# A change to a kernel

A Trainium2 kernel in Tile. Each change is traced through the code before it is run; then its result is given, and at the end why.

## The inputs

From the reference program:

~~~python
D_MODEL = 1024
BATCH = 1
SEQ = 512
DEPTH = 2
N_MIXERS = 3
GLA_HEADS = 4
GLA_DK = D_MODEL // 2 // GLA_HEADS
GLA_DV = D_MODEL // GLA_HEADS
GLA_RANK = 16
GLA_NORMALIZER = 16.0
GLA_CHUNK = 64
GLA_IN = 2 * GLA_HEADS * GLA_DK + 2 * GLA_HEADS * GLA_DV + GLA_RANK
GDN_HEADS = 8
GDN_DK = D_MODEL // GDN_HEADS
GDN_DV = D_MODEL // GDN_HEADS
GDN_CONV = 4
GDN_CHUNK = 64
GDN_CONV_CH = 2 * GDN_HEADS * GDN_DK + GDN_HEADS * GDN_DV
GDN_IN = GDN_CONV_CH + GDN_HEADS * GDN_DV + 2 * GDN_HEADS
SG_WIDTH = D_MODEL
SG_GROUPS = 8
SG_CHUNK = 128
D_FF = ((8 * D_MODEL // 3 + 127) // 128) * 128
FFN_CONV = 3
LN_EPS = 1e-5
RMS_EPS = 1e-6
ALPHA = (2 * DEPTH) ** 0.25
BETA = (8 * DEPTH) ** -0.25
N_GLA_LAYERS = len(range(0, DEPTH, N_MIXERS))
N_GDN_LAYERS = len(range(1, DEPTH, N_MIXERS))
N_SGU_LAYERS = len(range(2, DEPTH, N_MIXERS))
kernel_name = "hybrid_gla_gdn_sgu_convffn_deepnorm"
~~~

The reference program's inputs, by name, type and shape:

~~~text
x: float32 [1, 512, 1024]
gla_w_in: float32 [1, 1024, 3088]
gla_w_gk2: float32 [1, 16, 512]
gla_b_gk: float32 [1, 512]
gla_norm_w: float32 [1, 256]
gla_w_out: float32 [1, 1024, 1024]
gdn_w_in: float32 [1, 1024, 4112]
gdn_conv_w: float32 [1, 4, 3072]
gdn_a_log: float32 [1, 8]
gdn_dt_bias: float32 [1, 8]
gdn_norm_w: float32 [1, 128]
gdn_w_out: float32 [1, 1024, 1024]
sg_w_in: float32 [0, 1024, 2048]
sg_ln_g: float32 [0, 1024]
sg_ln_b: float32 [0, 1024]
sg_w_sp: float32 [0, 8, 128, 128]
sg_b_sp: float32 [0, 8, 128]
sg_w_out: float32 [0, 1024, 1024]
ffn_w_in: float32 [2, 1024, 5632]
ffn_conv_w: float32 [2, 3, 5632]
ffn_w_out: float32 [2, 2816, 1024]
ln_g: float32 [2, 2, 1024]
ln_b: float32 [2, 2, 1024]
~~~

## The kernel

This version passes the check below. Parts that the changes do not touch are left out, as marked.

~~~python
from contextlib import ExitStack
import concourse.bass as bass
import concourse.tile as tile
from concourse import mybir
from concourse.masks import make_identity
from concourse._compat import with_exitstack
F32 = mybir.dt.float32
F32R = mybir.dt.float32r
I32 = mybir.dt.int32
U8 = mybir.dt.uint8
AF = mybir.ActivationFunctionType
ALU = mybir.AluOpType
P = 128
D = 1024
S = 512
NTB = S // P
NC = D // P
DFF = 2816
NF = DFF // P
GH = 4
DH = 8
H0 = 32
ALPHA = 4.0 ** 0.25
FORMS = ("a11", "a22", "a12", "w1", "v2", "v3", "v4")
FOLD_ALL = {"b11": ("a11", 0), "t1": ("w1", 2), "t2": ("v2", 0), "b21": ("a12", 1), "t3": ("v3", 0), "b22": ("v4", 2),
            "t4": ("a22", 0)}
FOLD_NEW = {"b11": "b11", "t1": "b12", "t2": "b22", "b21": "b21", "t3": None, "b22": None, "t4": "b21"}
FOLD = [(n, FOLD_NEW[n], *FOLD_ALL[n]) for n in ("b11", "b21", "t1", "t2", "b22", "t3", "t4")]
LN_EPS = 1e-5
RMS_EPS = 1e-6
GLA_SCALE = 128.0 ** -0.5
GDN_SCALE = 128.0 ** -0.5
GROUPS = ((0, 8), (8, 16), (16, 22))
SLOTS = 45
FFN_SLOTS = 6
FOLDED = 6
AHEAD = 2
RAWB = 3
WB = 4
LOOKAHEAD = 2
TAIL = 4
HEADSTART = 4
INV_DELAY = 27.0
CONV_DELAY = 6.0
COLS_DELAY = 64.0
BASE_PACE = 1.8
RESID_DELAY = 24.0
def c4(t):
    return t.rearrange("p (c i) -> p c i", c=4)
def blk(i, n=P):
    return slice(i * n, i * n + n)
class Trunk:
    def __init__(self, ctx, tc):
# ... lines 54 to 57 left out
        ap = ec(tc.tile_pool(name="acts", bufs=1))
        self.xh = ap.tile([P, NC, S], F32R, name="xh", tag="xh")
        self.xl = ap.tile([P, NC, S], F32R, name="xl", tag="xl")
        self.wp = ec(tc.tile_pool(name="wts", bufs=WB))
        self.hp = ec(tc.tile_pool(name="resid", bufs=2 * NTB))
        self.rp = ec(tc.tile_pool(name="raws", bufs=RAWB))
        self.cp = ec(tc.tile_pool(name="const", bufs=1))
        self.sp = ec(tc.tile_pool(name="small", bufs=4))
        self.pp = ec(tc.tile_pool(name="ps", bufs=8, space=bass.MemoryType.PSUM))
        self.dp = ec(tc.tile_pool(name="scratch", bufs=1, space=bass.MemoryType.DRAM))
# ... lines 68 to 93 left out
        self.late = []
# ... lines 95 to 97 left out
    def uid(self, s):
        self.n += 1
        return f"{s}_{self.n}"
    def stage(self, name, slots):
        if self.mp is not None:
            self.mp.release()
        self.mp = self.tc.alloc_tile_pool(name=name, bufs=slots, reuse_waits="tile")
    def resets(self):
        self.reset = self.own([P, S], "reset")
        self.nc.vector.memset(self.reset, 1.0)
        self.nc.vector.memset(c4(self.reset)[:, :, 0:1], 0.0)
    def resid(self, s):
        return self.hp.tile([P, S], F32, name=self.uid(s), tag="h")
    def slot(self, s, dt=F32):
        return self.mp.tile([P, S], dt, name=self.uid(s), tag="slot")
    def room(self, s):
        return self.parts.pop(0) if self.parts else self.slot(s, F32R)
    def psum(self, s):
        return self.pp.tile([P, S], F32, name=self.uid(s), tag="bank")
    def small(self, shape, s, dt=F32, bufs=None):
        return self.sp.tile(shape, dt, name=self.uid(s), tag=s, bufs=bufs)
    def own(self, shape, s, dt=F32):
        return self.mp.tile(shape, dt, name=self.uid(s), tag=s, bufs=1)
    def keep(self, shape, s, dt=F32):
        return self.cp.tile(shape, dt, name=self.uid(s), tag=s)
    def spawn(self, gen, delay=0.0):
        self.tasks.append([self.clk + delay, gen])
    def set(self, name, delay=0.0):
        self.flags[name] = self.clk + delay
    def is_set(self, name):
        return name in self.flags and self.flags[name] <= self.clk
    def until(self, name):
        while not self.is_set(name):
            yield 0.4
    def pump(self):
        for t in list(self.tasks):
            if t[0] <= self.clk:
                try:
                    t[0] = self.clk + next(t[1])
                except StopIteration:
                    self.tasks.remove(t)
    def idle(self):
        self.clk = max(self.clk + 0.1, min(t[0] for t in self.tasks))
        self.pump()
    def wait(self, *names):
        while not all(self.is_set(x) for x in names):
            if not self.tasks:
                self.clk += 0.5
            else:
                self.idle()
    def drain(self):
        while self.tasks:
            self.idle()
    def mm(self, out, a, b, start=True, stop=True, joined=False):
        n = 1
        for d in b.shape[1:]:
            n *= d
        self.clk += n * (0.00045 if b.dtype == F32R else 0.00175)
        t = self.nc.tensor.matmul(out, a, b, start=start, stop=stop, skip_group_check=joined)
        if self.pin:
            self.tc.keep_in_program_order(t)
        if n == S:
            self.wide = t
        elif self.block is not None:
            self.behind(t, self.block)
            self.block = None
        return t
    def vec(self, cost, ready=0.0):
        self.dve = max(self.dve, self.clk + 0.2, ready) + cost
        return self.dve
    def tr(self, out, a, n=P):
        self.clk += 0.11
        t = self.nc.tensor.transpose(out, a, self.ident[:n, :n])
        if self.pin:
            self.tc.keep_in_program_order(t)
    def tr4(self, out, a):
        for j in range(4):
            self.tr(out[:, blk(j)], a[:, blk(j)])
    def mm4(self, out, a, b):
        for j in range(4):
            self.mm(out[:, blk(j)], a[:, blk(j)], b[:, blk(j)])
    def block_turn(self, apart):
        while self.clk < self.next_block:
            yield self.next_block - self.clk
        self.next_block = self.clk + apart
        self.block = self.wide
    def plan_fm(self, w, col):
        self.plan.append(("fm", w, col))
    def plan_tm(self, w, row, n, col, slots=False):
        self.plan.append(("tm", w, row, n, col, slots))
    def plan_rep(self, w, col):
        self.plan.append(("rep", w, col))
    def plan_pad(self, pieces):
        self.plan.append(("pad", pieces))
    def plan_out(self, w, row, n, tail=0):
        npair = (n + 1) // 2
        for hf in range(2):
            for cp in range(npair):
                self.plan_tm(w, row + 2 * cp * P, min(2, n - 2 * cp), hf * S, hf == 1 and cp >= npair - tail)
    def plan_fold(self, w, f0, f1):
        group = {"w": w, "f0": f0, "m": (f1 - f0) // 2}
        for name, quarter, _, _ in FOLD:
            for i in range(0, group["m"], 2):
                self.plan.append(("fold", group, name, quarter, i))
    @staticmethod
    def in_slots(item):
        return item[0] == "tm" and item[5]
    def issue(self, item):
# ... lines 206 to 210 left out
        raw = self.rp.tile([P, 1024], F32, name=self.uid("raw"), tag="raw")
# ... lines 212 to 242 left out
        wh = self.wp.tile([P, 1024], F32R, name=self.uid("wh"), tag="wh")
        wl = self.wp.tile([P, 1024], F32R, name=self.uid("wl"), tag="wl")
# ... lines 245 to 254 left out
    def issue_rep(self, w, col):
        nc = self.nc
        raw = self.rp.tile([P, 1024], F32, name=self.uid("raw"), tag="raw")
        r3 = raw[:, :P].rearrange("p (c f) -> p c f", c=NC)
        nc.sync.dma_start(r3, w[:, col:col + 16].rearrange("(c p) f -> p c f", p=P))
        self.held += 1
        wt = self.wp.tile([P, 1024], F32R, name=self.uid("wh"), tag="wh").rearrange("p (c f) -> p c f", c=NC)
        w5 = wt[:, :, :96].rearrange("p c (r t f) -> p c r t f", r=3, t=2)
        src = r3.unsqueeze(2).to_broadcast([P, NC, 3, 16])
        self.opening(nc.scalar.copy(w5[:, :, :, 0, :], src),
                     nc.vector.tensor_sub(w5[:, :, :, 1, :], src, w5[:, :, :, 0, :]))
        return wt
    def fold_load(self, group, quarter, i):
        w, m = group["w"], group["m"]
        n = min(2, m - i)
        if quarter == "b21":
            t = self.rp.tile([P, 1024], F32, name=self.uid("raw"), tag="raw")
        else:
            t = self.mp.tile([P, 1024], F32, name=self.uid(quarter), tag="folded", bufs=FOLDED)
        col = (int(quarter[2]) - 1) * S
        rows = w.rearrange("(c p) f -> p c f", p=P)
# ... lines 276 to 279 left out
    def issue_fold(self, group, name, quarter, i):
        nc = self.nc
        n = min(2, group["m"] - i)
        cols = slice(0, n * S)
# ... lines 284 to 290 left out
        wh = self.wp.tile([P, 1024], F32R, name=self.uid("wh"), tag="wh")
        wl = self.wp.tile([P, 1024], F32R, name=self.uid("wl"), tag="wl")
# ... lines 293 to 295 left out
    def prefetch(self):
        while self.issued < min(len(self.plan), self.taken + self.look):
            self.load_ahead(self.issued + 1)
            item = self.plan[self.issued]
            if self.held == WB and not self.in_slots(item):
                break
            self.ready.append(self.issue(item))
            self.issued += 1
        self.load_ahead(self.taken + self.look + AHEAD)
    def load_ahead(self, until):
        self.loaded = max(self.loaded, self.issued)
        while self.loaded < min(len(self.plan), until) and self.plan[self.loaded][0] == "fold":
            _, group, _, quarter, i = self.plan[self.loaded]
            if quarter:
                self.fold_load(group, quarter, i)
            self.loaded += 1
    def weight(self):
        self.taken += 1
        self.prefetch()
        return self.ready.pop(0)
    def spend(self):
        self.held -= 1
        self.prefetch()
    def fm_mms(self, ps, w, lo, hi, late=False):
        o = ps[:, lo:hi]
        if not isinstance(w, list):
# ... lines 322 to 370 left out
    def tm_terms(self, ps, ah, al, wh, wl, first, last, joined=False):
        self.mm(ps, ah, wh, first, False, joined)
        self.mm(ps, ah, wl, False, False, joined)
        self.mm(ps, al, wh, False, last, joined)
    def tm_half(self, a, n, tail, done, slots=False, pieces=1):
        npair = (n + 1) // 2
        ps = [[self.psum("tm") for _ in range(pieces if tb == NTB - 1 else 1)] for tb in range(NTB)]
        def terms(tb, cp, w, piece=None):
            for i in range(len(ps[tb])) if piece is None else (piece,):
                cols = blk(i, S // len(ps[tb]))
                for j in range(min(2, n - 2 * cp)):
                    c = 2 * cp + j
                    self.tm_terms(ps[tb][i][:, cols], *a(c, tb), *(t[:, cols] for t in w[j]), c == 0, c == n - 1)
            self.pump()
        for cp in range(npair - tail):
# ... lines 386 to 401 left out
    def x_tm(self, done):
        a = lambda c, tb: (self.xh[:, c, blk(tb)], self.xl[:, c, blk(tb)])
        self.tm_half(a, NC, 1, done)
    def out_proj(self, a, n, first, final, pieces=1):
        nc = self.nc
        self.st = [None] * NTB
        for hf in range(2):
            def done(tb, ps, piece=None, cols=slice(0, S), hf=hf):
                h, ps = self.h[tb][hf][:, cols], ps[:, cols]
                if first:
                    self.wait(("h", tb, hf))
# ... lines 413 to 430 left out
    def out_rows(self, a, n, final, pieces):
# ... lines 432 to 437 left out
        for tb in range(NTB):
            for hf in range(2):
# ... lines 440 to 446 left out
                for i in range(m):
                    cols = blk(i, S // m)
                    for c in range(n):
                        self.tm_terms(ps[i][:, cols], *a(c, tb), *(t[:, cols] for t in w[c]), c == 0, c == n - 1)
                        if c % 2:
                            self.pump()
                    h = self.h[tb][hf][:, cols]
                    nc.vector.tensor_add(h, h, ps[i][:, cols])
                    nc.vector.bn_stats(self.st[tb][:, hf + i, :], h)
                    self.vec(1.4, self.clk + 0.4)
# ... lines 457 to 459 left out
    def exp_ln_table(self):
        load = self.nc.scalar.preload_act_table_set("natural_log_exp_and_others")
        self.tc.keep_in_program_order(load)
        self.table(load)
    def behind(self, ins, other):
        self.tc.add_manual_dep(
            ins.ins, other.ins.name,
            mybir.DependencyInfo(mybir.DependencyClass.NoSync, mybir.DependencyReason.DATA), reason="order")
    def table(self, ins):
        if self.tabled is not None:
            self.behind(ins, self.tabled)
        self.tabled = ins
    def split_out(self, dst_h, dst_l, src):
        return self.nc.scalar.copy(dst_h, src), self.nc.vector.tensor_sub(dst_l, src, dst_h)
    def opening(self, *parts):
        if self.first is not None:
            for ins, other in zip(parts, self.first):
                self.behind(ins, other)
        self.first = parts
    def rsqrt(self, y, x, n):
        nc = self.nc
        t = self.small([P, n], f"rs_t{n}", bufs=2)
        yi = y.bitcast(I32)
        nc.vector.tensor_single_scalar(yi, x.bitcast(I32), 1, op=ALU.logical_shift_right)
        nc.vector.tensor_scalar(yi, yi, -1.0, float(0x5F3759DF), op0=ALU.mult, op1=ALU.add)
        nc.vector.tensor_scalar_mul(x, x, -0.5)
        for _ in range(3):
            nc.vector.tensor_mul(t, y, x)
            nc.vector.tensor_mul(t, t, y)
            nc.vector.scalar_tensor_tensor(y, t, 1.5, y, ALU.add, ALU.mult)
    def columns(self, specs):
        loads = []
        for i, (rows, n, dst) in enumerate(specs):
            if i % 4 == 0:
                t = self.slot("rows")
            r = t[:, blk(i % 4)]
            self.nc.gpsimd.dma_start(r[:n, :], rows)
            loads.append((r, n, dst))
        yield 4.0 + len(specs)
        ps, at = self.psum("cols"), 0
        for r, n, dst in loads:
            self.tr(ps[:, at:at + n], r[:n, :], n)
# ... lines 502 to 506 left out
    def x_part(self, tb, hf):
        ps = self.psum("xT")
        self.tr4(ps, self.h[tb][hf])
        xs = (slice(None), slice(4 * hf, 4 * hf + 4), blk(tb))
        parts = self.split_out(self.xh[xs], self.xl[xs], c4(ps))
        if hf:
            self.set(("x", tb))
        return parts
    def load_x(self, x):
        nc = self.nc
        self.h = [[self.resid("h") for _ in range(2)] for _ in range(NTB)]
        def load(tb, hf):
            nc.sync.dma_start(self.h[tb][hf], x[blk(tb), blk(hf, S)])
            self.set(("h", tb, hf))
# ... lines 521 to 524 left out
        self.look = 0
        self.tc.keep_in_program_order(nc.scalar.copy(self.warm, self.one))
        ps = self.psum("warm")
        for _ in range(2):
# ... lines 529 to 541 left out
        def between():
            self.opening(*self.x_part(1, 1))
            self.look = 1
            self.prefetch()
            for tb in range(2, NTB):
                for hf in range(2):
                    load(tb, hf)
            self.look = LOOKAHEAD
        self.between = between
        def second():
            for tb in range(2, NTB):
                for hf in range(2):
                    self.last = self.x_part(tb, hf)
                yield 1.2
            for t, row in self.late:
                nc.gpsimd.tensor_copy(t[:, :1], self.xl[:, NC - 1, S - 1:].bitcast(F32))
                nc.gpsimd.dma_start(t, row.partition_broadcast(P))
        self.spawn(second(), 7.0)
    def ln_consts(self, g, b):
        self.lg, self.lb = self.keep([P, 4 * NC], "lg"), self.keep([P, 4 * NC], "lb")
        self.keep([P, 24], "pad")
        self.specs = [(w.rearrange("i j (c p) -> (i j c) p", p=P), 4 * NC, t)
                      for w, t in ((g, self.lg), (b, self.lb))]
    def ln_begin(self, li, g, b):
        self.li = li
        self.gb = None
        self.gb_rows = (g, b)
        for tb in range(NTB):
            self.flags.pop(("x", tb), None)
    def ln_gb(self, room=None):
        if self.gb is None:
            self.gb = []
            for src in self.gb_rows:
                for hf in range(2):
                    t = room.pop(0) if room else self.slot("gb")
                    self.nc.sync.dma_start(t, src[blk(hf, S)].partition_broadcast(P))
                    self.gb.append(t)
        return self.gb
    def sqrt_table(self):
        load = self.nc.scalar.preload_act_table_set("sqrt_and_others")
        self.tc.keep_in_program_order(load)
        self.table(load)
# ... lines 584 to 599 left out
    def ln(self, tb, spill=False):
# ... lines 601 to 611 left out
        for hf in range(2):
# ... lines 613 to 615 left out
            for j in range(4):
                c = li * NC + 4 * hf + j
                nc.scalar.activation(xf[:, blk(j)], ps[:, blk(j)], AF.Identity,
                                     bias=self.lb[:, c:c + 1], scale=self.lg[:, c:c + 1])
            xs = (slice(None), slice(4 * hf, 4 * hf + 4), blk(tb))
            if hf == 0:
                nc.vector.tensor_copy(self.xh[xs], c4(xf))
                self.vec(0.42, self.clk + 1.8)
            else:
                nc.scalar.copy(self.xh[xs], c4(xf))
            nc.vector.tensor_sub(self.xl[xs], c4(xf), self.xh[xs])
            ready = self.vec(0.7, self.clk + (2.6 if hf else 0.0))
        self.set(("x", tb), max(0.1, ready - self.clk))
        yield 0.0
        if spill:
            for hf in range(2):
                nc.gpsimd.dma_start(self.hd[blk(tb), blk(hf, S)], h[hf])
            self.h[tb] = None
            return
# ... lines 635 to 638 left out
        for hf in range(2):
            nc.gpsimd.tensor_mul(h[hf], h[hf], gb[hf])
            nc.gpsimd.tensor_add(h[hf], h[hf], gb[2 + hf])
            self.set(("h", tb, hf))
            yield 5.0
    def ln_out(self, tb, out):
        nc = self.nc
        gb, h = self.ln_gb(), self.h[tb]
        def center(mv):
            for hf in range(2):
                nc.vector.scalar_tensor_tensor(h[hf], h[hf], mv[:, 0:1], gb[hf], ALU.subtract, ALU.mult)
        mv, rs = self.ln_stats(tb, center)
        for hf in range(2):
            m = 2 if tb == 1 and hf else 1
            for i in range(m):
                cols = blk(i, S // m)
                nc.vector.scalar_tensor_tensor(h[hf][:, cols], h[hf][:, cols], rs, gb[2 + hf][:, cols],
                                               ALU.mult, ALU.add)
                (nc.sync, nc.scalar)[i].dma_start(out[blk(tb), hf * S + cols.start:hf * S + cols.stop],
                                                  h[hf][:, cols])
        yield 0.0
    def unspill(self, gb_rows):
# ... lines 661 to 663 left out
        for hf in range(2):
            for tb in range(NTB):
                t = self.resid("h")
                nc.gpsimd.dma_start(t, self.hd[blk(tb), blk(hf, S)])
                self.h[tb][hf] = t
            for i in range(2):
                nc.gpsimd.dma_start(gb[2 * i + hf], gb_rows[i][blk(hf, S)].partition_broadcast(P))
        def affine():
            for hf in range(2):
                for tb in range(NTB):
                    t = self.h[tb][hf]
                    nc.vector.tensor_mul(t, t, gb[hf])
                    nc.vector.tensor_add(t, t, gb[2 + hf])
                    self.set(("h", tb, hf))
                    yield 1.8
        self.spawn(affine(), 9.0)
    def ffn_plan(self, w_in, w_out):
        for f0, f1 in GROUPS:
            for f in range(f0, f1):
                self.plan_fm(w_in, f * P)
                self.plan_fm(w_in, DFF + f * P)
            if f1 < NF:
                self.plan_fold(w_out, f0, f1)
            else:
                for hf in range(2):
                    for f in range(f0, f1, 2):
                        self.plan_tm(w_out, f * P, min(2, f1 - f), hf * S, True)
    def ffn_consts(self, conv_w):
        cw = self.keep([P, 6 * NF], "ffn_cw" + str(len(self.specs)))
        rows = conv_w.rearrange("k (b p) -> (k b) p", p=P)
        n = 4 * NF
        self.specs += [(rows[:n], n, cw[:, :n]), (rows[n:], 2 * NF, cw[:, n:])]
        return cw
    def ffn_conv(self, ps, cw, b, a):
        nc = self.nc
        tap = lambda k: cw[:, k * 2 * NF + b:k * 2 * NF + b + 1]
        nc.scalar.activation(a, ps, AF.Identity, scale=tap(2))
        for d in (1, 2):
            nc.vector.scalar_tensor_tensor(a[:, d:], ps[:, :S - d], tap(2 - d), a[:, d:], ALU.mult, ALU.add)
        return a
    def ffn(self, cw, li, g, b, final, out=False):
        nc = self.nc
        self.stage(f"ffn{li}", FFN_SLOTS)
        fine = lambda: tuple(self.mp.tile([P, 1792], F32R, name=self.uid(n), tag=n, bufs=4) for n in ("fh", "fl"))
        for gi, (f0, f1) in enumerate(GROUPS):
            act, items, forms = {}, [], []
            last = gi == len(GROUPS) - 1
            if last:
                self.parts = [t[:, blk(i, S)] for _ in range(4) for t in fine() for i in range(3)]
                for _ in range(FOLDED):
                    t = self.mp.tile([P, 1024], F32, name=self.uid("b"), tag="folded", bufs=FOLDED)
                    self.parts += [t[:, blk(i, S)].bitcast(F32R) for i in range(2)]
            for f in range(f0, f1):
                def gate(ps, f=f):
                    a = self.ffn_conv(ps, cw, f, self.slot("conv"))
                    nc.scalar.activation(a, a, AF.Gelu)
                    act[f] = a
                def up(ps, f=f, f1=f1):
                    odd = (f - f0) % 2
                    if not odd:
                        t = self.mp.tile([P, 2048], F32, name=self.uid("form"), tag="form", bufs=2)
# ... lines 725 to 742 left out
                def plain(ps, f=f, f1=f1):
                    u = self.ffn_conv(ps, cw, NF + f, self.slot("conv"))
                    nc.vector.tensor_mul(u, u, act.pop(f))
                    t = self.room("gh"), self.room("gl")
                    self.split_out(*t, u)
                    forms.append(t)
                    if f == f1 - 3:
                        self.look = 5
                items += [gate, plain if last else up]
            self.fm_items(items)
            if last:
                self.drain()
                self.ln_begin(li, g, b)
                if out:
                    t = self.mp.tile([P, 2048], F32, name=self.uid("form"), tag="form", bufs=2)
# ... lines 758 to 763 left out
    def folded(self, forms, first):
# ... lines 765 to 784 left out
        for name, _, form, at in FOLD:
            f = FORMS.index(form) * 256
            for i in range(0, m, 2):
                w = self.weight()
                n = min(2, m - i)
                for r in range(2):
                    ps = banks[at][r]
                    for j in range(n):
                        _, fh, fl = forms[i + j]
                        cols = slice(f + r * P, f + r * P + P)
                        begin = name == uses[at][0] and i + j == 0
                        end = i + j == m - 1
                        self.tm_terms(ps, fh[:, cols], fl[:, cols], *w[j], begin, end, True)
                    if i + 2 >= m:
                        update(name, r, ps)
# ... lines 800 to 802 left out
    def split_y(self, y, hf, sg):
        for tb in range(NTB):
            ps = self.psum("yT")
            self.tr4(ps, sg[tb][hf])
            y[tb][hf] = t = self.slot("yh", F32R), self.slot("yl", F32R)
            self.split_out(*t, ps)
            self.set(("y", tb, hf), 1.5)
    def gates(self, nw, width, sg):
        nc = self.nc
        r = S // width
        for hf in range(2):
            def done(tb, ps, hf=hf):
                t = self.slot("sg")
                nc.scalar.activation(t, ps, AF.Silu)
                t3 = t.rearrange("p (r d) -> p r d", r=r)
                nc.vector.tensor_mul(t3, t3, nw.unsqueeze(1).to_broadcast([P, r, width]))
                sg[tb][hf] = t
                self.set(("sg", tb, hf), 2.0)
            self.x_tm(done)
    def gla_plan(self, w_in, w_out):
        for hd in range(GH):
            self.plan_fm(w_in, hd * P)
            self.plan_fm(w_in, 512 + hd * P)
            if hd == 0:
                self.plan_rep(w_in, 3072)
        for base in (1024, 2048):
            for hf in range(2):
                for cp in range(NC // 2):
                    self.plan_tm(w_in, 2 * cp * P, 2, base + hf * S)
        self.plan_out(w_out, 0, NC, TAIL)
    def gla_consts(self, w_gk2, b_gk, norm_w):
        nc = self.nc
        self.gk2 = self.own([96, S], "gk2", F32R)
        def factor():
            raw = self.slot("gk")
            nc.gpsimd.tensor_copy(raw[:, :1], self.xl[:, NC - 1, 255:256].bitcast(F32))
            for i in range(6):
                nc.gpsimd.dma_start(raw[16 * i:16 * i + 16, :], w_gk2)
            yield 8.0
            yield from self.until(("x", NTB - 1))
            self.behind(nc.scalar.copy(self.gk2, raw[:96, :]), self.last[0])
            self.behind(nc.vector.tensor_sub(self.gk2[32:64, :], raw[32:64, :], self.gk2[32:64, :]), self.last[1])
        self.spawn(factor(), 3.0)
        self.gla_nw = self.own([P, 256], "gla_nw")
        self.late.append((self.gla_nw, norm_w))
        mk = self.slot("maskf")
        nc.gpsimd.memset(mk, 1.0)
        m3 = c4(mk)
        nc.gpsimd.affine_select(m3, m3, pattern=[[0, 4], [1, P]], compare_op=ALU.is_ge, fill=0.0,
                                base=0, channel_multiplier=-1)
        nc.gpsimd.memset(m3[0:64, :, 64:128], 0.0)
        self.gla_mask = self.own([P, S], "gla_mask", U8)
        nc.gpsimd.tensor_copy(self.gla_mask, mk)
        self.b_gk = self.own([P, 4], "gla_b")
        self.spawn(self.columns([(b_gk.rearrange("(n p) -> n p", p=P), 4, self.b_gk)]), 12.0)
    def gla(self, li, g, b):
        nc = self.nc
        self.flags = {f: t for f, t in self.flags.items() if f[0] in ("x", "h")}
        q, k, prep = [None] * GH, [None] * GH, [None] * GH
        lr = self.slot("lr", F32R)
        sct = []
        for i in range(2):
            t = self.slot("sc")
            nc.gpsimd.memset(t, 0.0)
            sct.append(t)
        def lr_done(ps):
            self.exp_ln_table()
            nc.scalar.copy(lr[:96, :], ps[:96, :])
            nc.vector.tensor_sub(lr[64:96, :], ps[64:96, :], lr[64:96, :])
            for hd in range(GH):
                self.spawn(prepare(hd), 4.0 + 6.0 * hd)
        def qk_done(ps, hd, which):
            t = self.slot("qk")
            if which == 0:
                nc.scalar.mul(t, ps, GLA_SCALE)
                q[hd] = t
            else:
                nc.scalar.copy(t, ps)
                k[hd] = t
                self.set(("qk", hd), 1.0)
        def prepare(hd):
            ps = self.psum("z")
            self.mm(ps, self.gk2[:, blk(hd)], lr[:96, :])
            z, na = self.slot("z"), self.slot("na")
            nc.scalar.activation(z, ps, AF.Identity, bias=self.b_gk[:, hd:hd + 1])
            nc.vector.scalar_tensor_tensor(na, z, -1.0, z, ALU.mult, ALU.min)
            nc.scalar.activation(na, na, AF.Exp)
            nc.scalar.activation(na, na, AF.Ln, bias=self.one)
            yield 2.0
            nc.vector.scalar_tensor_tensor(z, z, 0.0, na, ALU.min, ALU.subtract)
            bc = self.slot("bc")
            nc.vector.tensor_tensor_scan(bc, self.reset, z, 0.0, ALU.mult, ALU.add)
            b8 = bc.rearrange("p (c i) -> p c i", c=8)
            b4 = c4(bc)
            sc = 1.0 / 16.0
            e2 = self.slot("e2")
# ... lines 899 to 902 left out
            nc.scalar.activation(e2, e2, AF.Exp, scale=-sc)
            yield 2.0
            e4 = self.slot("e4")
            nc.vector.tensor_sub(c4(e4), b4[:, :, 127:128].to_broadcast([P, 4, P]), b4)
            nc.scalar.activation(e4, e4, AF.Exp, scale=sc)
            e5 = self.slot("e5")
            e54 = c4(e5)
            be = b4[:, :, 63:64].to_broadcast([P, 4, 64])
            nc.vector.tensor_sub(e54[:, :, 0:64], be, b4[:, :, 0:64])
            nc.vector.tensor_sub(e54[:, :, 64:128], b4[:, :, 64:128], be)
            nc.scalar.activation(e5, e5, AF.Exp, scale=sc)
            nc.scalar.activation(bc, bc, AF.Exp, scale=sc)
            dec = self.small([P, 4], "dec")
            yield from self.until(("qk", hd))
            nc.vector.tensor_copy(dec, b4[:, :, 127])
            nc.vector.tensor_mul(e1, e1, q[hd])
            nc.vector.tensor_mul(e2, e2, k[hd])
            yield 2.0
            nc.vector.tensor_mul(e4, e4, k[hd])
            nc.vector.tensor_mul(e54[:, :, 0:64], e54[:, :, 0:64], c4(k[hd])[:, :, 0:64])
            nc.vector.tensor_mul(e54[:, :, 64:128], e54[:, :, 64:128], c4(q[hd])[:, :, 64:128])
            yield 2.0
            nc.vector.tensor_mul(bc, bc, q[hd])
            prep[hd] = (e1, e2, bc, e4, e5, dec)
            q[hd] = k[hd] = None
            self.set(("prep", hd), 2.0)
        items = []
        for hd in range(GH):
            for which in range(2):
                items.append(lambda ps, hd=hd, which=which: qk_done(ps, hd, which))
        items.insert(2, lr_done)
        self.fm_items(items)
        self.pin = False
        v = [[None, None] for _ in range(NTB)]
        ss = self.own([P, GH, 4], "gla_ss")
        rr = self.own([P, GH, 4], "gla_rr")
        o = [None] * GH
        sg = [[None, None] for _ in range(NTB)]
        y = [[None, None] for _ in range(NTB)]
        def core(hd):
            yield from self.until(("prep", hd))
            if hd > 0:
                yield from self.until(("scores", hd - 1))
            qe, ke, qd, kd, cx, dec = prep[hd]
            pa = self.psum("sa")
            self.mm4(pa, ke, qe)
            scr = sct[hd % 2]
            if hd > 1:
                yield from self.until(("core", hd - 2))
            nc.vector.copy_predicated(scr, self.gla_mask, pa)
            px = self.psum("sx")
            for ck in range(4):
                late = slice(ck * P + 64, ck * P + P)
                self.mm(px[:64, late], cx[:, ck * P:ck * P + 64], cx[:, late])
            nc.scalar.copy(c4(scr)[:64, :, 64:128], c4(px)[:64, :, 64:128])
            pk = self.psum("kt")
            self.tr4(pk, kd)
            kt = self.slot("kt")
            nc.scalar.copy(kt, pk)
            self.set(("scores", hd))
            yield 2.0
            vh, v0 = hd // 2, (hd % 2) * 256
            yield from self.until(("v", 3, vh))
            if hd > 0:
                yield from self.until(("outs", hd - 1))
            vv = [v[ck][vh][:, v0:v0 + 256] for ck in range(4)]
            st, o[hd] = ([self.slot(s), self.slot(s)] for s in ("state", "o"))
            half = lambda t, ck: t[ck // 2][:, blk(ck % 2, 256)]
            pd = [self.psum("ds") for _ in range(2)]
            for ck in range(3):
                self.mm(half(pd, ck), kt[:, blk(ck)], vv[ck])
            for ck in range(3):
                if ck == 0:
                    nc.vector.tensor_copy(half(st, ck), half(pd, ck))
                else:
                    nc.vector.scalar_tensor_tensor(half(st, ck), half(st, ck - 1), dec[:, ck:ck + 1], half(pd, ck),
                                                   ALU.mult, ALU.add)
            yield 1.2
            self.set(("outs", hd))
            po = [self.psum("o") for _ in range(2)]
            for ck in range(4):
                self.mm(half(po, ck), scr[:, blk(ck)], vv[ck], True, ck == 0)
                if ck > 0:
                    self.mm(half(po, ck), qd[:, blk(ck)], half(st, ck - 1), False, True)
            for i in range(2):
                nc.scalar.copy(o[hd][i], po[i])
            for ck in range(4):
                nc.scalar.activation(half(po, ck), half(po, ck), AF.Square, accum_out=ss[:, hd, ck:ck + 1])
            yield 1.0
            prep[hd] = None
            x = self.small([P, 4], "gla_x")
            nc.vector.tensor_scalar(x, ss[:, hd, :], 1.0 / 256.0, RMS_EPS, op0=ALU.mult, op1=ALU.add)
            self.rsqrt(rr[:, hd, :], x, 4)
            self.set(("core", hd), 1.0)
        def finish(hf):
            for tb in range(NTB):
                yield from self.until(("sg", tb, hf))
            for hd in (2 * hf, 2 * hf + 1):
                yield from self.until(("core", hd))
            for tb in range(NTB):
# ... lines 1003 to 1011 left out
        for hf in range(2):
            def v_done(tb, ps, hf=hf):
                v[tb][hf] = t = self.slot("v")
                nc.scalar.copy(t, ps)
                self.set(("v", tb, hf), 2.4)
            self.x_tm(v_done)
# ... lines 1018 to 1021 left out
    def mixer_out(self, y, li, g, b, final=None):
        self.ln_begin(li, g, b)
        def a(c, tb):
            hf = c // 4
            self.wait(("y", tb, hf))
            return tuple(t[:, blk(c % 4)] for t in y[tb][hf])
        self.out_proj(a, NC, True, self.ln)
    def gdn_plan(self, w_in, w_out):
        for hd in range(DH):
            if hd == HEADSTART:
                self.plan_pad([(w_in, 4096, 8, 0), (w_in, 4104, 8, H0)])
            self.plan_fm(w_in, 1024 + hd * P)
        for base in (2048, 0):
            for hd in range(DH):
                self.plan_fm(w_in, base + hd * P)
        for hf in range(2):
            for cp in range(NC // 2):
                self.plan_tm(w_in, 2 * cp * P, 2, 3072 + hf * S)
        self.plan_out(w_out, 0, NC, TAIL)
    def gdn_consts(self, conv_w, a_log, dt_bias, norm_w):
        nc = self.nc
        self.gdn_cw = self.keep([P, 96], "gdn_cw")
        self.specs.append((conv_w.rearrange("k (b p) -> (k b) p", p=P), 96, self.gdn_cw))
        self.gdn_nw = self.keep([P, P], "gdn_nw")
        self.late.append((self.gdn_nw, norm_w))
        self.gdn_al = self.keep([P, 2], "gdn_al")
        nc.gpsimd.dma_start(self.gdn_al[H0:H0 + 8, 0:1], a_log.unsqueeze(1))
        nc.gpsimd.dma_start(self.gdn_al[H0:H0 + 8, 1:2], dt_bias.unsqueeze(1))
    def gdn_conv(self, ps, b, a):
        nc = self.nc
        tap = lambda k: self.gdn_cw[:, k * 24 + b:k * 24 + b + 1]
        nc.scalar.activation(a, ps, AF.Identity, scale=tap(3))
        for d in (1, 2, 3):
            self.conv = nc.vector.scalar_tensor_tensor(a[:, d:], ps[:, :S - d], tap(3 - d), a[:, d:],
                                                       ALU.mult, ALU.add)
        self.table(nc.scalar.activation(a, a, AF.Silu))
        return a
    def gdn(self, li, g, b):
# ... lines 1060 to 1062 left out
        self.resets()
        hs = slice(H0, H0 + 8)
        al = self.gdn_al
        spilled = self.gb_rows
# ... lines 1067 to 1074 left out
        ba = self.slot("ba")
        nc.gpsimd.memset(ba[:64, :], 0.0)
        def ba_done(ps):
            self.exp_ln_table()
# ... lines 1079 to 1088 left out
            nc.vector.tensor_tensor_scan(ba[hs, :], self.reset[hs, :], z[hs, :], 0.0, ALU.mult, ALU.add)
            nc.gpsimd.dma_start(self.drow, ba[hs, :])
            self.spawn(decays(), 12.0)
        def decays():
            for hd in range(DH):
                pj[hd] = dt = self.slot("dt")
                nc.gpsimd.dma_start(dt, self.drow[hd].partition_broadcast(P))
            ps = self.psum("bat")
            for ck in range(4):
# ... lines 1098 to 1110 left out
            for hd in range(DH):
                dt = pj[hd]
                self.table(nc.scalar.activation(dt, dt, AF.Exp))
                nc.vector.tensor_copy(ebl[:, hd, :], c4(dt)[:, :, 127])
                self.set(("dt", hd), 0.6 * hd + 1.0)
            self.table(nc.scalar.activation(eb, bh, AF.Exp))
# ... lines 1117 to 1119 left out
        def squares(which, hd):
            for i in (hd, hd + 1):
                pt = self.psum("qkT")
                self.tr4(pt, (q, k)[which][i])
                for ck in range(4):
                    nc.scalar.activation(pt[:, blk(ck)], pt[:, blk(ck)], AF.Square,
                                         accum_out=ssq[:, which, i, ck:ck + 1])
                self.set(("ssq", which, i))
        def k_done(ps, hd):
            k[hd] = self.gdn_conv(ps, 8 + hd, self.resid("conv"))
            if hd % 2:
                self.spawn(k_task(hd - 1), CONV_DELAY)
                self.spawn(k_task(hd), CONV_DELAY)
        def q_done(ps, hd):
            q[hd] = self.gdn_conv(ps, hd, self.slot("conv"))
            if hd % 2:
                self.spawn(q_task(hd - 1), CONV_DELAY)
        def k_task(hd):
# ... lines 1138 to 1146 left out
            pg = self.psum("pg")
            self.mm4(pg, t, t)
            am[hd] = a = self.slot("am")
            for ck in range(4):
                nc.vector.scalar_tensor_tensor(a[:, blk(ck)], pg[:, blk(ck)], bn[:, hd, ck:ck + 1],
                                               pj[hd][:, blk(ck)], ALU.mult, ALU.mult)
            for qq in range(4):
                r = blk(qq, 32)
                u = hd // 4 * 64 + qq * 16 + hd % 4 * 4
                (nc.gpsimd, nc.sync)[qq % 2].dma_start(self.dblk[u:u + 4].rearrange("c j i -> j c i"), c4(a)[r, :, r])
            self.set(("am", hd), 2.0)
        def q_task(hd):
            squares(0, hd)
            for i in (hd, hd + 1):
                yield from self.until(("am", i))
            for i in (hd, hd + 1):
                pq = self.psum("pq")
                self.mm4(pq, k[i], q[i])
                nc.vector.tensor_mul(pj[i], pj[i], pq)
                nc.gpsimd.affine_select(c4(pj[i]), c4(pj[i]), pattern=[[0, 4], [1, P]], compare_op=ALU.is_ge,
                                        fill=0.0, base=0, channel_multiplier=-1)
                self.set(("pj", i), 2.0)
        tt = self.mp.tile([P, 2 * S], F32, name=self.uid("tt"), tag="tt", bufs=1)
        m2 = self.mp.tile([P, 2 * S], F32, name=self.uid("m2"), tag="m2", bufs=1)
        t3 = tt.rearrange("p (i c) -> p i c", i=32)
        m3 = m2.rearrange("p (j i) -> p j i", j=32)
        nc.gpsimd.memset(tt, 0.0)
        nc.gpsimd.memset(tt[:, 0:1024:33], 1.0)
        def base():
            for hd in range(DH):
# ... lines 1177 to 1180 left out
            tmp = self.mp.tile([P, 256], F32, name=self.uid("tmp"), tag="tmp", bufs=1)
            for j in range(31):
                n, m = 31 - j, j + 1
                tv = tmp[:, :n * m].rearrange("p (i c) -> p i c", i=n)
                nc.vector.tensor_tensor(tv, m3[:, j, j + 1:].unsqueeze(2).to_broadcast([P, n, m]),
                                        t3[:, j, :m].unsqueeze(1).to_broadcast([P, n, m]), ALU.mult)
                nc.vector.tensor_add(t3[:, j + 1:, :m], t3[:, j + 1:, :m], tv)
# ... lines 1188 to 1192 left out
            for pair in range(4):
                t = self.slot("T")
                t8 = t.rearrange("p (u i) -> p u i", u=8)
                nc.gpsimd.memset(t8[:32, :, 32:], 0.0)
                for hd in (2 * pair, 2 * pair + 1):
                    rm[hd] = self.slot("rm")
                    nc.gpsimd.memset(rm[hd], 0.0)
                for qq in range(4):
                    rw = blk(qq, 32)
# ... lines 1202 to 1205 left out
                    for i in range(2):
                        (nc.sync, nc.gpsimd)[qq % 2].dma_start(
                            c4(rm[2 * pair + i])[rw, :, rw],
                            self.dinv[u + 4 * i:u + 4 * i + 4].rearrange("c j i -> j c i"))
                self.spawn(inverse(pair, t8), INV_DELAY)
                yield 4.5
        def inverse(pair, t8):
            heads = [(i, 2 * pair + i, ck, 4 * i + ck) for i in range(2) for ck in range(4)]
            a, r = ([c4(t[2 * pair + i]) for i in range(2)] for t in (am, rm))
            yield from self.block_turn(1.8)
            vs = self.slot("V")
            low, up = slice(0, 32), slice(32, 64)
            pv = [self.psum("V") for _ in range(2)]
            for i, hd, ck, u in heads:
                for n, o in enumerate((0, 64)):
                    m = slice(o + 32, o + 64)
                    self.mm(pv[n][m, blk(u, 32)], a[i][o:o + 32, ck, m], t8[o:o + 32, u, low])
            nc.scalar.copy(vs[up, :256], pv[0][up, :256])
            nc.vector.tensor_copy(vs[96:, :256], pv[1][96:, :256])
            yield 2.4
            yield from self.block_turn(3.0)
            pr = [self.psum("R") for _ in range(2)]
            for i, hd, ck, u in heads:
                self.mm(pr[0][up, blk(u, 32)], r[i][up, ck, up], vs[up, blk(u, 32)])
                for n, o in ((1, 64), (0, 0)):
                    m = slice(o + 32, o + 64)
                    self.mm(pr[n][o:o + 32, blk(u, 32)], vs[m, blk(u, 32)], r[i][m, ck, m])
            nc.scalar.copy(t8[up, :, low], pr[0][up, :256].rearrange("p (u i) -> p u i", u=8))
            for n, o in enumerate((0, 64)):
                for i in range(2):
# ... lines 1236 to 1240 left out
            for i, hd, ck, u in heads:
                self.mm(pv[64:, blk(u, 64)], a[i][:64, ck, 64:], t8[:64, u, :])
            nc.scalar.copy(vs[64:, :], pv[64:, :])
            yield 2.4
            yield from self.block_turn(1.8)
            pr = self.psum("R")
            for i, hd, ck, u in heads:
                self.mm(pr[:64, blk(u, 64)], vs[64:, blk(u, 64)], r[i][64:, ck, 64:])
            for i in range(2):
                nc.vector.tensor_copy(r[i][:64, :, 64:], pr[:64, blk(i, 256)].rearrange("p (c i) -> p c i", c=4))
# ... lines 1251 to 1255 left out
        def v_done(ps, hd):
            vc[hd % 2] = self.gdn_conv(ps, 16 + hd, self.slot("conv"))
            if hd % 2:
                self.spawn(v_task(list(vc), hd - 1), 2 * CONV_DELAY)
        def norms(which, to):
            for hd in range(DH):
                yield from self.until(("ssq", which, hd))
            yield 2.0
            x = self.small([P, 32], "gd_x")
            nc.vector.tensor_scalar_add(x, ssq[:, which].rearrange("p h c -> p (h c)"), RMS_EPS)
            y = to.rearrange("p h c -> p (h c)")
            self.rsqrt(y, x, 32)
            if which:
                nc.vector.scalar_tensor_tensor(y, x, -2.0, y, ALU.mult, ALU.mult)
            self.set(("norms", which), 3.0)
# ... lines 1271 to 1288 left out
        def chain(g):
# ... lines 1290 to 1296 left out
            for ck in range(4):
                sl, one = blk(ck), slice(ck, ck + 1)
                vv = yy = v[g][ck]
                if ck > 0:
                    ps = self.psum("ks")
                    for w, hd in heads:
                        self.mm(ps[:, w], k[hd][:, sl], s[:, w])
                    yy = self.slot("yy")
                    for w, hd in heads:
# ... lines 1306 to 1309 left out
                for w, hd in heads:
                    self.mm(ps[:, w], rm[hd][:, sl], yy[:, w])
                vn = self.slot("vn")
                for w, hd in heads:
# ... lines 1314 to 1321 left out
                if ck > 0:
                    ps = self.psum("qs")
                    for w, hd in heads:
                        self.mm(ps[:, w], q[hd][:, sl], s[:, w])
                    for w, hd in heads:
                        nc.vector.tensor_scalar_mul(vv[:, w], ps[:, w], eb[:, hd, one])
                yield 1.4
                if ck < 3:
                    ps = self.psum("s")
                    for w, hd in heads:
                        self.mm(ps[:, w], kd[:, w], vn[:, w])
                    if ck == 0:
                        nc.vector.tensor_copy(s, ps)
# ... lines 1335 to 1339 left out
                for w, hd in heads:
                    self.mm(ps[:, w], pj[hd][:, sl], vn[:, w])
                if ck == 0:
                    nc.vector.tensor_copy(vv, ps)
# ... lines 1344 to 1350 left out
            yield from self.until(("norms", 0))
            hs4 = slice(4 * g, 4 * g + 4)
            x = self.small([P, 16], "gd_x2")
            rs = self.small([P, 16], "gd_rs2")
# ... lines 1355 to 1362 left out
        def finish(hf):
            for tb in range(NTB):
                yield from self.until(("sg", tb, hf))
            yield from self.until(("r2", hf))
            for tb in range(NTB):
                t = sg[tb][hf]
                for hd in range(4 * hf, 4 * hf + 4):
                    w = blk(hd % 4)
                    nc.vector.scalar_tensor_tensor(t[:, w], v[hf][tb][:, w], r2[:, hd, tb:tb + 1], t[:, w],
                                                   ALU.mult, ALU.mult)
            yield 2.4
            self.split_y(y, hf, sg)
# ... lines 1375 to 1379 left out
        for which, to in ((1, rk), (0, rr)):
# ... lines 1381 to 1412 left out
):
# ... lines 1414 to 1418 left out
    t.hd = t.dp.tile([S, D], F32, name="hd", tag="hd")
    t.dblk = t.dp.tile([P, 32, 32], F32, name="dblk", tag="dblk")
    t.drow = t.dp.tile([DH, S], F32, name="drow", tag="drow")
    t.dinv = t.dp.tile([P, 32, 32], F32, name="dinv", tag="dinv")
    t.dinvt = t.dp.tile([P, 32, 32], F32, name="dinvt", tag="dinvt")
# ... lines 1424 to 1435 left out
_INS = ['x', 'gla_w_in', 'gla_w_gk2', 'gla_b_gk', 'gla_norm_w', 'gla_w_out', 'gdn_w_in', 'gdn_conv_w', 'gdn_a_log',
        'gdn_dt_bias', 'gdn_norm_w', 'gdn_w_out', 'ffn_w_in', 'ffn_conv_w', 'ffn_w_out', 'ln_g', 'ln_b']
_OUTS = [((1, 512, 1024), 'float32')]
def kernel(**inputs):
# ... lines 1440 to 1446 left out
    for name in _INS:
        a = _np.ascontiguousarray(inputs[name])
        arrays[f"in_{name}_dram"] = a
        args.append(nc.dram_tensor(f"in_{name}_dram", a.shape, _mybir.dt.from_np(a.dtype), kind="ExternalInput").ap())
    for i, (shape, dtype) in enumerate(_OUTS):
        dt = _mybir.dt.from_np(_np.dtype(dtype))
        args.append(nc.dram_tensor(f"out_{i}_dram", shape, dt, kind="ExternalOutput").ap())
# ... lines 1454 to 1459 left out
~~~

## The check

Each version is built for the chip and then run in the instruction-level simulator with its race detector on. The run must end, and the outputs must be finite and agree with the reference within bounds. A version can fail by a data race, a semaphore race, a deadlock, NaN or inf, wrong values, a read of memory that it has not written, or a refusal by the build. The simulator fills memory that was never written with NaN and refuses most reads of bytes that still belong to an earlier tile. Tile gives a tile its slot at its first write; tiles of one tag take their slots in the order in which the code first writes them, while other ready work may be reordered; a deadlock over slots is found when the kernel is built. The race detector takes semaphore waits and drains, with what follows from them, as order. Queue order serves between TensorE's matmuls and transposes, except in the row-tile case below; on another engine it does not order a compute instruction's write after an earlier compute instruction's read, whatever the distance. It also counts as data races, when nothing orders them, two engines on one PSUM bank and 32-partition quadrant, reads included; two matmuls from different row tiles of one tiling mode into one bank and quadrant; and two Pool instructions in which different Q7 cores both read or both write the same 16 partitions, the cores being counted from each operand's start partition. A wait on an engine's compute instruction covers its earlier compute instructions. Most reads of SBUF or PSUM bytes last written under another tensor's name are refused, padding included.

## Change 1, to the kernel above

~~~diff
--- before.py
+++ after.py
@@ -850,7 +850,6 @@
         m3 = c4(mk)
         nc.gpsimd.affine_select(m3, m3, pattern=[[0, 4], [1, P]], compare_op=ALU.is_ge, fill=0.0,
                                 base=0, channel_multiplier=-1)
-        nc.gpsimd.memset(m3[0:64, :, 64:128], 0.0)
         self.gla_mask = self.own([P, S], "gla_mask", U8)
         nc.gpsimd.tensor_copy(self.gla_mask, mk)
         self.b_gk = self.own([P, 4], "gla_b")
@@ -945,16 +944,16 @@
                 yield from self.until(("scores", hd - 1))
             qe, ke, qd, kd, cx, dec = prep[hd]
             pa = self.psum("sa")
-            self.mm4(pa, ke, qe)
+            for ck in range(4):
+                early, late = blk(2 * ck, 64), blk(2 * ck + 1, 64)
+                self.mm(pa[:64, early], ke[:, early], qe[:, early])
+                self.mm(pa[64:, late], ke[:, late], qe[:, late])
+                self.mm(pa[:64, late], cx[:, early], cx[:, late])
             scr = sct[hd % 2]
             if hd > 1:
                 yield from self.until(("core", hd - 2))
-            nc.vector.copy_predicated(scr, self.gla_mask, pa)
-            px = self.psum("sx")
-            for ck in range(4):
-                late = slice(ck * P + 64, ck * P + P)
-                self.mm(px[:64, late], cx[:, ck * P:ck * P + 64], cx[:, late])
-            nc.scalar.copy(c4(scr)[:64, :, 64:128], c4(px)[:64, :, 64:128])
+            for rows, cols in ((slice(0, 64), slice(0, P)), (slice(64, P), slice(64, P))):
+                nc.vector.copy_predicated(*(c4(x)[rows, :, cols] for x in (scr, self.gla_mask, pa)))
             pk = self.psum("kt")
             self.tr4(pk, kd)
             kt = self.slot("kt")
~~~

### Trace

1. The diff, hunk by hunk.
- Hunk 1 (`gla_consts`): removes `nc.gpsimd.memset(m3[0:64, :, 64:128], 0.0)` on slot `maskf`, which feeds `gla_mask` (U8).
- Hunk 2a (`core`): `mm4(pa, ke, qe)` becomes 12 matmuls with 64 output partitions and 64 columns, all into bank `pa` (pool `ps`, tag `bank`), reading `ke`, `qe`, `cx`.
- Hunk 2b: the whole-tile `copy_predicated` becomes two partial ones over `scr`, `gla_mask`, `pa`. Tile `px`, its four matmuls and the ScalarE copy into `scr` are removed.

2. Mask values. `affine_select` with `pattern=[[0, 4], [1, P]]`, `channel_multiplier=-1`, `base=0`, `is_ge` keeps 1.0 where i − p ≥ 0 and fills 0.0 elsewhere. With the memset gone:
- rows 0..63, columns 0..63: triangle i ≥ p, unchanged;
- rows 0..63, columns 64..127: i − p ≥ 1, so all 1, formerly 0;
- rows 64..127, columns 0..63: i − p ≤ −1, so all 0;
- rows 64..127, columns 64..127: triangle, unchanged.
The upper-right block now passes through the predicated copy, which needs the cross term in `pa` at that place.

3. Pool neighbours after the removal. The sequence becomes `memset(mk, 1.0)`, `affine_select(m3, m3)`, `tensor_copy(self.gla_mask, mk)`. Every operand spans partitions 0..127 from partition 0, so core k works on partitions 16k..16k+15 in all three. The Trainium skill, "GPSIMD Engine Reference", warns about reading partitions a different core wrote in the instruction before. No such read exists here. `tensor_copy` now reads all of `mk` as written by `affine_select`, and that dependency stands without the memset.

4. The matmul loop by hand. `blk(i, 64)` is `slice(64i, 64i+64)`.
- ck=0: early 0:64, late 64:128.
- ck=1: early 128:192, late 192:256.
- ck=3: early 384:448, late 448:512, which ends at S = 512.
For each ck, `pa[0:64, early]` = ke_earlyᵀ·qe_early, `pa[64:128, late]` = ke_lateᵀ·qe_late and `pa[0:64, late]` = cx_earlyᵀ·cx_late. The stationary operand is [128, 64], the moving operand [128, 64] and the output [64, 64] fp32. The shapes agree.

5. Do these equal the old values? The old `mm4` gave `pa[r, c]` = ke[:, ck·128+r]·qe[:, ck·128+c]. For rows 64..127 and columns 64..127 that is ke_late against qe_late, the same as the second new matmul. The top-left block matches the first. The third has the operands of the removed `self.mm(px[:64, late], cx[:, ck * P:ck * P + 64], cx[:, late])` and lands on the same rows and columns, now in `pa`. The numbers are identical, block for block.

6. Are the outputs legal? The operands start at SBUF partition 0 with K = 128, and the outputs start at PSUM partition 0 or 64. The Trainium skill, "TensorE: Matmul & The Clock Gate", has the tile's row come from the operands' start partition and its column from the output's start partition, at 0/32/64/96. The positions are (0, 0) and (0, 64), both allowed. Each output is 256 bytes inside one bank.

7. Is there a row-tile conflict in bank `pa`? All 12 matmuls read partitions 0..127, which is a single row tile. `pa[:64]` covers quadrants 0 and 1, and `pa[64:]` covers quadrants 2 and 3, so only the column tile varies. The check accepts queue order between TensorE instructions of one row tile, and the twelve byte ranges are disjoint.

8. Written-bits. `mm` defaults to `start=True, stop=True`, so each matmul is a complete group. The Trainium skill, "PSUM — Partial Sum Buffer", says `first_mm` clears the bits, not the data, over the bank on the quadrants written. The third matmul of ck=0 clears the bits of `pa[0:64, 0:64]` and leaves its data readable. No matmul without `first_mm` follows in `pa`, so cleared bits cost nothing. Each group is closed before the next opens, so no two groups are open together with `joined=False`.

9. What the predicated copies read.
- First: rows 0:64, columns 0:128 of each of 4 chunks. Columns 0:64 come from the first matmul and 64:128 from the third. All are written under the name `pa`.
- Second: rows 64:128, columns 64:128, from the second matmul.
The block `pa[64:128, early]` is never written now and would hold an earlier tile's bytes. Does either copy touch it? The second pair is `(slice(64, P), slice(64, P))`, whose columns begin at 64, and the first pair stops at row 63. The unwritten block is not read.

10. Operands of the copies. `scr` and `gla_mask` are in SBUF and `pa` is the only PSUM input. The same `rows` slice goes to all three, so start partitions agree (0, then 64) and no two SBUF operands start in different quadrants. Each view is [64, 4, 128] or [64, 4, 64], with partitions in dim 0 only. The fp32 offsets of 256 bytes are element-aligned, and the U8 mask may start anywhere. Whether the builder limits the dims of `copy_predicated` the Trainium skill does not say. The shapes are equal across operands, with two free dims.

11. Contents of `scr`. `nc.gpsimd.memset(t, 0.0)` zeroes both `sct` tiles once. The positions written are the two triangles and the full upper-right block, the same set as before and the same for every head. hd=2 reuses `sct[0]` and hd=3 reuses `sct[1]`, each overwriting exactly those positions. The lower-left block and the areas under the diagonals stay 0.0. `self.mm(half(po, ck), scr[:, blk(ck)], vv[ck], True, ck == 0)` reads only written bytes.

12. Order on `scr`. For hd > 1, `until(("core", hd - 2))` still precedes the copies, so head hd−2's `po` matmuls are traced first and Tile puts a write-after-read wait on the copies. The two copies write disjoint rows. The removed ScalarE copy takes with it a wait on the `px` matmuls, a wait on the earlier DVE write of `scr`, and the wait of the `po` matmul on ScalarE for `scr`. The DVE copies now supply all of that data, and the `po` matmuls depend on them directly.

13. Engines on bank `pa`. TensorE writes and VectorE reads, within one tile, and Tile serializes two engines on the same bank of a tile. The second copy (quadrants 2, 3) depends on the ck=3 late matmul. The first (quadrants 0, 1) depends on the last matmul of ck=3. ScalarE does not touch `pa`. The next tile in this bank waits for the release after both copies.

14. Slots and pacing. Each head takes one `bank` tile fewer, and no SBUF tile is added. The trace clock per head was 4×128×0.00175 + 4×64×0.00175 = 0.896 + 0.448 = 1.344. It is now 12×64×0.00175 = 1.344, so the interleaving of tasks barely moves. Only the 0.896/0.448 split around the `("core", hd - 2)` wait changes. `cx` is now read before that wait, and it is complete once `("prep", hd)` is set. The spawn of `core` and parts of `prepare` are left out and are not judged.

15. Weighing. No certain fault turned up, and the values match the old ones block by block. The riskiest new access is the read of a partly written `pa`, closed by the pair `(slice(64, P), slice(64, P))`, which skips the unwritten block. The smaller risk is the builder's handling of sliced three-dimensional `copy_predicated` operands. The version should pass.

Verdict before the run: it passes the check (chance of passing: 88 in 100).

### Result

The version passed the check. It also gave the right result on a Trainium2 chip.

## Why change 1 passed

A near version read memory that it had not written, or went out of bounds:

~~~text
RuntimeError: Attempt to read data for psum tensor sa_134_751 (id: 28) accessed memory that's potentially conflicting with
  - z_82_524 (line 116, id: 18)
~~~

From that version to this one:

~~~diff
--- before.py
+++ after.py
@@ -953,5 +953,6 @@
             if hd > 1:
                 yield from self.until(("core", hd - 2))
-            nc.vector.copy_predicated(scr, self.gla_mask, pa)
+            for rows, cols in ((slice(0, 64), slice(0, P)), (slice(64, P), slice(64, P))):
+                nc.vector.copy_predicated(*(c4(x)[rows, :, cols] for x in (scr, self.gla_mask, pa)))
             pk = self.psum("kt")
             self.tr4(pk, kd)
~~~

The change narrows what TensorE writes in `pa`. `mm4` filled all 128 × 512 elements. The new loop writes three 64 × 64 blocks per chunk: `pa[:64, early]`, `pa[64:, late]` and `pa[:64, late]`. The block `pa[64:, early]` stays unwritten: partitions 64..127, columns 0:64, 128:192, 256:320 and 384:448.

The check's rule decides the case: most reads of SBUF or PSUM bytes last written under another tensor's name are refused, and a `copy_predicated` input is among them. The near version kept `nc.vector.copy_predicated(scr, self.gla_mask, pa)`, whose access pattern spans the whole tile. Its message names `sa_134_751`, a `pa` tile, against `z_82_524`, a tile from `self.psum("z")` in `prepare` with the same `bank` tag. The message gives no offsets, but the unwritten block is the only part of `pa` that its matmuls do not write, and the version that skips it, with no other line changed, passes. The mask is 0 there, and the read was refused all the same. In the original kernel, `self.mm4(pa, ke, qe)` protected that line by writing every byte.

The pairs `(slice(0, 64), slice(0, P))` and `(slice(64, P), slice(64, P))` cover exactly the three written blocks. Removing the memset leaves ones in the mask at rows 0:64, columns 64:128, so the `cx` product reaches `scr`. The simulator pass and the chip run confirm this version; no chip run of the near version is shown.

The trace in hindsight. Step 9 decided it: it listed the written blocks of `pa`, found `pa[64:128, early]` unwritten and closed the risk with `(slice(64, P), slice(64, P))`, the line the near version lacked. The build and the run settle the doubt of steps 10 and 15 over sliced three-dimensional `copy_predicated` operands. The pass also settles step 8 on `joined=False` and step 13 on bank order for the schedule that was built. Step 14 rested in part on left-out lines, the spawn of `core` and parts of `prepare`, and said so.

To carry over. When a change replaces a full-tile matmul into a PSUM tile with partial-block matmuls, list the blocks written and check each reader's access pattern against that list. A predicated copy counts as a reader of its whole pattern, even where its mask is zero.
